# A change to a kernel

A Trainium2 kernel in Tile. Each change is traced through the code before it is run; then its result is given, and at the end why.

## The inputs

From the reference program:

~~~python
D_MODEL = 1024
BATCH = 1
SEQ = 512
DEPTH = 2
HEAD_DIM = 64
RET_HEADS = 4
DSA_HEADS = 4
DIL_HEADS = 8
RET_W = RET_HEADS * HEAD_DIM
DSA_W = DSA_HEADS * HEAD_DIM
DIL_W = DIL_HEADS * HEAD_DIM
D_MIX = RET_W + DSA_W + DIL_W
RET_CHUNK = 128
RET_ROPE_BASE = 10000.0
KV_LATENT = 128
IDX_HEADS = 8
IDX_DIM = 64
TOPK_MAX = 256
QUERY_BLOCK = 128
DIL_PATTERNS = ((128, 1), (512, 4), (2048, 16))
D_FF = 4 * D_MODEL
NORM_EPS = 1e-6
RET_COLS = 4 * RET_W
DSA_SIZES = (DSA_W, KV_LATENT, IDX_HEADS * IDX_DIM, IDX_DIM, IDX_HEADS)
DSA_COLS = sum(DSA_SIZES)
DIL_COLS = 3 * DIL_W
N_IN = RET_COLS + DSA_COLS + DIL_COLS
kernel_name = 'hymba_style_retention_dsa_dilated_hybrid'
_drawn_inputs = setup_inputs
def setup_inputs(seed: int = 0) -> dict:
    key = jax.random.key(seed)
    ks = jax.random.split(key, 12)
    f32 = jnp.float32
    def nrm(k, shape, scale):
        return jax.random.normal(k, shape, f32) * scale
    return {
        'x': nrm(ks[0], (BATCH, SEQ, D_MODEL), 1.0),
        'attn_norm_w': 1.0 + nrm(ks[1], (DEPTH, D_MODEL), 0.02),
        'w_in': nrm(ks[2], (DEPTH, D_MODEL, N_IN), D_MODEL ** -0.5),
        'ret_norm_w': 1.0 + nrm(ks[3], (DEPTH, RET_HEADS, HEAD_DIM), 0.02),
        'dsa_kv_norm_w': 1.0 + nrm(ks[4], (DEPTH, KV_LATENT), 0.02),
        'dsa_w_uk': nrm(ks[5], (DEPTH, KV_LATENT, DSA_W), KV_LATENT ** -0.5),
        'dsa_w_uv': nrm(ks[6], (DEPTH, KV_LATENT, DSA_W), KV_LATENT ** -0.5),
        'w_out': nrm(ks[7], (DEPTH, D_MIX, D_MODEL), D_MIX ** -0.5),
        'mlp_norm_w': 1.0 + nrm(ks[8], (DEPTH, D_MODEL), 0.02),
        'w_up': nrm(ks[9], (DEPTH, D_MODEL, D_FF), D_MODEL ** -0.5),
        'w_down': nrm(ks[10], (DEPTH, D_FF, D_MODEL), D_FF ** -0.5),
        'final_norm_w': 1.0 + nrm(ks[11], (D_MODEL,), 0.02),
    }
def setup_inputs(seed=0):
    import zlib
    import numpy as np
    out = dict(_drawn_inputs(seed))
    spreads = {}
    factors = {'ret_norm_w': 7.404, 'dsa_kv_norm_w': 8.0, 'final_norm_w': 2.838}
    for name, (base, spread) in spreads.items():
        noise = np.random.default_rng([zlib.crc32(name.encode()), seed]).standard_normal(out[name].shape)
        drawn = base * np.exp(spread * noise) if base else spread * noise
        out[name] = jnp.asarray(drawn.astype(out[name].dtype))
    for name, factor in factors.items():
        out[name] = (out[name] * factor).astype(out[name].dtype)
    return out
~~~

## The kernel

This version passes the check below.

~~~python
from contextlib import ExitStack
import numpy as np
import concourse.bass as bass
import concourse.tile as tile
from concourse import mybir
F32 = mybir.dt.float32
F32R = mybir.dt.float32r
AF = mybir.ActivationFunctionType
ALU = mybir.AluOpType
AX = mybir.AxisListType
PSUM = bass.MemoryType.PSUM
P = 128
S = 512
NT = S // P
D = 1024
KB = D // P
DEPTH = 2
HD = 64
D_FF = 4096
EPS = 1e-6
BIG = 1e30
SENT = -3.4028234663852886e38
N_SEL = 128
C_RET, C_DSA, C_DIL = 0, 1024, 1992
C_CKV, C_QI, C_KI = C_DSA + 256, C_DSA + 384, C_DSA + 896
UP = (0, 4, 1, 5, 2, 6, 3, 7)
PRODUCTS = (("P1", 0), ("P5", 3), ("P6", 4), ("P7", 5), ("P4", 2), ("P2", 1), ("P3", 6))
RAWB = 3
PB = 3
RWB = 3
FILL = 'q1 c,k1,q2,k2,q3,k3,s0 v,,s1'
RET = (2, 1, 2, 1, 0, 0, 2, 1, 2, 1, 0, 0, 0)
OFF = (0, 128, 384, 768)
W_IDX_SCALE = 8 ** -0.5 * 64 ** -0.5
O_ID = 0
O_DIL = O_ID + 128
O_CAUS = O_DIL + 512
O_CT = O_CAUS + 128
O_COS = O_CT + 128
O_SIN = O_COS + 128
O_SCL = O_SIN + 128
O_G = O_SCL + 8
O_PW = O_G + 2
N_CST = O_PW + 8
def constants():
    f = np.float32
    c = np.zeros((P, N_CST), f)
    i = np.arange(P)
    c[:, O_ID:O_ID + 128] = np.eye(P, dtype=f)
    for k in range(NT):
        d = k * P + i[:, None] - i[None, :]
        n = ((d >= 0) & (d <= 128)).astype(int) + ((d >= 0) & (d % 4 == 0)) + ((d >= 0) & (d % 16 == 0))
        m = np.where(n > 0, -np.log(np.maximum(n, 1)), BIG)
        o = O_DIL + (NT - 1 - k) * P
        c[:, o:o + P] = m.astype(f)
    d = i[:, None] - i[None, :]
    c[:, O_CAUS:O_CAUS + P] = np.where(d >= 0, 0.0, BIG)
    c[:, O_CT:O_CT + P] = (d <= 0)
    pos = np.arange(S, dtype=f)
    inv = f(10000.0) ** (-np.arange(32, dtype=f) / f(32))
    ang = pos[:, None] * inv[None, :]
    c[:, O_COS:O_COS + 128] = np.cos(ang).reshape(NT, P, 32).transpose(1, 0, 2).reshape(P, 128)
    c[:, O_SIN:O_SIN + 128] = np.sin(ang).reshape(NT, P, 32).transpose(1, 0, 2).reshape(P, 128)
    for h in range(4):
        lg = np.log(1.0 - 2.0 ** (-5.0 - h))
        c[:, O_SCL + h] = np.exp((i + 1.0) * lg)
        c[:, O_SCL + 4 + h] = 0.125 * np.exp(-(i + 1.0) * lg)
        c[(h % 2) * 64:(h % 2) * 64 + 64, O_G + h // 2] = np.exp(128.0 * lg)
    c[:, O_PW:O_PW + 8] = -0.5
    return c
def bc(ap, dims):
    return bass.AP(ap.tensor, ap.offset, [list(ap.ap[0])] + [list(d) for d in dims])
class Kern:
    UB = 5
    def __init__(self, nc, tc, ctx, A, out):
        self.nc, self.tc, self.A, self.out = nc, tc, A, out
        pool = self.pool
        self.p1 = pool(ctx, "const", 1)
        self.pact = pool(ctx, "act", 4)
        self.praw = pool(ctx, "raw", RAWB)
        self.pw = pool(ctx, "w", self.UB)
        self.pv = pool(ctx, "v", 4)
        self.pp = pool(ctx, "p", PB)
        self.psm = pool(ctx, "sm", 16)
        self.pmm = pool(ctx, "mm", 2, PSUM)
        self.pat = pool(ctx, "at", 4, PSUM)
        self.prt = pool(ctx, "rt", 2, PSUM)
        self.n = 0
        self.c = self.p1.tile([P, N_CST], F32, name="cst")
        nc.sync.dma_start(self.c, A["cst"])
        self.ident = self.c[:, O_ID:O_ID + 128]
        self.sv = self.p1.tile([P, 2, 4 * HD], F32R, name="sv")
        for z in range(4):
            nc.vector.tensor_scalar(self.sv[:, z // 2, (z % 2) * P:(z % 2 + 1) * P], self.ident, 0.0, None, op0=ALU.mult)
        self.dram = ctx.enter_context(tc.tile_pool(name="dram", bufs=1, space=bass.MemoryType.DRAM))
        self.xd = self.dram.tile([S, D], F32, name="xd")
        self.x = [None] * NT
    def pool(self, ctx, n, b, s=None):
        return ctx.enter_context(self.tc.tile_pool(name=n, bufs=b, space=s) if s else
                                 self.tc.tile_pool(name=n, bufs=b))
    def attention_pools(self, ctx, L):
        pool = lambda n, b: self.pool(ctx, "%s%d" % (n, L), b)
        self.pmix = pool("mix", 4)
        self.pk = pool("k", 2)
        self.ph = pool("ph", 2)
        self.pt = pool("pt", 2)
        self.psc = pool("sc", 1)
        self.prw = pool("rw", RWB)
    def t(self, pool, shape, dt, tag):
        self.n += 1
        return pool.tile(shape, dt, tag=tag, name=f"{tag}_{self.n}")
    def mm(self):
        return self.t(self.pmm, [P, 512], F32, "mm")
    def at(self):
        return self.t(self.pat, [P, 512], F32, "at")
    def work(self, dt=F32):
        return self.t(self.pp, [P, 512], dt, "P")
    def rwork(self, dt=F32):
        return self.t(self.prw, [P, 512], dt, "rw")
    def small(self):
        return self.t(self.psm, [P, 16], F32, "sm")[:, 0:8]
    def plan(self):
        A = self.A
        ch = []
        def tgroup(key, w, c0, kbs=(0, 2, 4, 6), r0=0):
            for k in kbs:
                ch.append((key + (k,), [w[r0 + k * P:r0 + (k + 2) * P, c0:c0 + 512].rearrange("(k p) c -> p k c", p=P)]))
        def wblocks(key, w, c0, n):
            for b in range(n) if isinstance(n, int) else n:
                ch.append((key + (b,), [w[:, c0 + b * P:c0 + (b + 1) * P].rearrange("(k p) c -> p k c", p=P)]))
        for L in range(DEPTH):
            wi, wo, wu, wd = A["w_in"][L], A["w_out"][L], A["w_up"][L], A["w_down"][L]
            tgroup((L, "rqk"), wi, 0)
            ch.append(((L, "ki"), [wi[:, C_KI:C_KI + 72].rearrange("(k p) c -> p k c", p=P)]))
            wblocks((L, "qi"), wi, C_QI, 4)
            tgroup((L, "rvg"), wi, 512)
            tgroup((L, "dv"), wi, C_DIL + 1024)
            for f in ["q0", "k0"] + FILL.replace(",", " ").split():
                if f == "c":
                    wblocks((L, "ckv"), wi, C_CKV, 1)
                elif f == "v":
                    ch.append(((L, "ukv"), [A["dsa_w_uk"][L], A["dsa_w_uv"][L]]))
                else:
                    n, c0 = {"q": ("dq", C_DIL), "k": ("dk", C_DIL + 512), "s": ("sq", C_DSA)}[f[0]]
                    wblocks((L, n, int(f[1])), wi, c0 + int(f[1]) * P, 1)
            for h in range(2):
                tgroup((L, "o", h), wo, h * 512, (4, 6))
            for h in range(2):
                tgroup((L, "o", h), wo, h * 512, (0, 2))
            for f in range(4):
                for b in UP:
                    wblocks((L, "up", f), wu, f * 1024, [b])
                for pr in PRODUCTS:
                    for g in range(2):
                        ch.append(((L, "dn", f, pr[0], g), None))
        self.chunks = ch
        self.units, self.raws = {}, {}
        self.nprep = self.ndma = 0
        for _ in range(RAWB):
            self.dma()
        for _ in range(self.UB):
            self.prep()
    def dma(self):
        if self.ndma >= len(self.chunks):
            return
        key, src = self.chunks[self.ndma]
        if src is None:
            self.ndma += 1
            self.dma()
            return
        raw = self.t(self.praw, [P, 1024], F32, "raw")
        o = 0
        for s in src:
            n = int(np.prod(s.shape[1:]))
            dst = raw[:, o:o + n]
            self.nc.sync.dma_start(dst.rearrange("p (k c) -> p k c", c=s.shape[2]) if len(s.shape) == 3 else dst, s)
            o += n
        self.raws[self.ndma] = raw[:, :o]
        self.ndma += 1
    def prep(self):
        if self.nprep >= len(self.chunks):
            return
        key = self.chunks[self.nprep][0]
        src = self.down_factor(*key[3:]) if key[1] == "dn" else self.raws.pop(self.nprep)
        n = src.shape[1]
        u = self.t(self.pw, [P, 2, 1024], F32R, "w")
        hi, lo = u[:, 0, :n], u[:, 1, :n]
        self.nc.scalar.copy(hi, src)
        on_dve = key[1] in ("dn", "rqk", "ki", "qi") or (key[1] == "up" and key[2:] not in ((0, 0), (0, 1), (0, 2)))
        eng = self.nc.vector if on_dve else self.nc.gpsimd
        eng.tensor_tensor(lo, src, hi.bitcast(F32), op=ALU.subtract)
        self.units[key] = u
        self.nprep += 1
        self.dma()
    def load_down(self, L, f):
        w = self.A["w_down"][L]
        self.B = {}
        for i, j in ((0, 0), (0, 1), (1, 1), (1, 0)):
            b = self.t(self.prd, [P, 4, 512], F32, "rd")
            r = f * 1024 + i * 512
            self.nc.sync.dma_start(b, w[r:r + 512, j * 512:(j + 1) * 512].rearrange("(k p) c -> p k c", p=P))
            self.B[i, j] = b
    def down_factor(self, key, g):
        B = {k: b[:, 2 * g:2 * g + 2, :].rearrange("p k c -> p (k c)") for k, b in self.B.items()}
        sub = lambda o, a, b: self.nc.vector.tensor_tensor(o, a, b, op=ALU.subtract)
        t = B[0, 0]
        if key == "P5":
            sub(t, B[0, 1], t)
        elif key == "P6":
            sub(t, B[1, 1], t)
        elif key == "P4":
            sub(t, B[1, 0], t)
        elif key == "P7":
            t = B[0, 1]
            sub(t, B[1, 1], t)
        elif key == "P2":
            t = B[1, 0]
        elif key == "P3":
            t = B[1, 1]
        return t
    def unit(self, key):
        return self.units[key]
    def done(self, n=1):
        for _ in range(n):
            self.prep()
    def wform(self, u, act, cols, ps, kstep=None, toks=(0, S)):
        ks = kstep or cols
        for k in range(KB):
            wh, wl = u[:, 0, k * ks:k * ks + cols], u[:, 1, k * ks:k * ks + cols]
            ah, al = (act[k // 2][:, j, k % 2, toks[0]:toks[1]] for j in range(2))
            for j, (a, b) in enumerate(((wh, ah), (wh, al), (wl, ah))):
                self.nc.tensor.matmul(ps[:cols, toks[0]:toks[1]], a, b, start=(k == 0 and j == 0),
                                      stop=(k == KB - 1 and j == 2))
    def tform(self, us, act, t, ps):
        n = 0
        tot = 3 * sum(len(ks) for _, ks in us)
        for u, ks in us:
            for i, k in enumerate(ks):
                wh, wl = u[:, 0, i * 512:(i + 1) * 512], u[:, 1, i * 512:(i + 1) * 512]
                ah, al = (act[k // 2][:, j, k % 2, t * P:(t + 1) * P] for j in range(2))
                for a, b in ((ah, wh), (ah, wl), (al, wh)):
                    self.nc.tensor.matmul(ps, a, b, start=(n == 0), stop=(n == tot - 1))
                    n += 1
    def tr(self, out, in_, n=P):
        self.nc.tensor.transpose(out, in_, self.ident[:n, :n])
    def norm_stats(self, t):
        nc = self.nc
        ss = self.small()
        for h in range(2):
            j = self.work()
            nc.scalar.activation(j, self.x[t][:, h * 512:(h + 1) * 512], AF.Square, scale=1.0 / 32,
                                 accum_out=ss[:, h:h + 1])
        v = self.small()
        nc.vector.scalar_tensor_tensor(v[:, 0:1], ss[:, 0:1], EPS, ss[:, 1:2], op0=ALU.add, op1=ALU.add)
        r = self.small()
        nc.gpsimd.tensor_tensor(r[:, 0:1], v[:, 0:1], self.c[:, O_PW:O_PW + 1], op=ALU.pow)
        return r
    def wbcast(self, src):
        wb = self.t(self.p1, [P, D], F32, "wb")
        self.nc.sync.dma_start(wb, src.partition_broadcast(P))
        return wb
    def norm(self, t, wb, act):
        nc = self.nc
        hn = [self.work(), None]
        nc.gpsimd.tensor_tensor(hn[0], self.x[t][:, 0:512], wb[:, 0:512], op=ALU.mult)
        r = self.norm_stats(t)
        for h in range(2):
            if h == 0:
                nc.vector.tensor_scalar(hn[0], hn[0], r[:, 0:1], None, op0=ALU.mult)
            else:
                hn[1] = self.work()
                nc.vector.scalar_tensor_tensor(hn[1], self.x[t][:, 512:1024], r[:, 0:1], wb[:, 512:1024],
                                               op0=ALU.mult, op1=ALU.mult)
            ps = self.at()
            for k in range(4):
                self.tr(ps[:, k * P:(k + 1) * P], hn[h][:, k * P:(k + 1) * P])
            psv = ps.rearrange("p (k c) -> p k c", k=4)
            for g in range(2):
                dst = act[h * 2 + g]
                hi = dst[:, 0, :, t * P:(t + 1) * P]
                nc.scalar.copy(hi, psv[:, 2 * g:2 * g + 2])
                nc.vector.tensor_tensor(dst[:, 1, :, t * P:(t + 1) * P], psv[:, 2 * g:2 * g + 2], hi.bitcast(F32),
                                        op=ALU.subtract)
    def act_tiles(self):
        return [self.act_part() for _ in range(4)]
    def mix_part(self):
        return self.t(self.pmix, [P, 2, 2, S], F32R, "mix")
    def act_part(self):
        return self.t(self.pact, [P, 2, 2, S], F32R, "act")
    def evac_q(self, ps, scale):
        nc = self.nc
        q = self.t(self.pk, [P, 2, S], F32R, "Q")
        for s in range(2):
            r, o = (slice(0, 64), slice(64, 128)) if s == 0 else (slice(64, 128), slice(0, 64))
            if scale == 1.0:
                nc.scalar.copy(q[r, s, :], ps[r, :])
                nc.vector.tensor_tensor(q[o, s, :], ps[r, :], q[r, s, :].bitcast(F32), op=ALU.subtract)
            else:
                nc.scalar.activation(q[r, s, :], ps[r, :], AF.Copy, scale=scale)
                nc.vector.scalar_tensor_tensor(q[o, s, :], ps[r, :], scale, q[r, s, :].bitcast(F32),
                                               op0=ALU.mult, op1=ALU.subtract)
        return q
    def evac_k(self, ps):
        nc = self.nc
        kh = self.t(self.pk, [P, 2, S], F32R, "KH")
        kl = self.t(self.pk, [P, S], F32R, "KL")
        for s in range(2):
            r, o = (slice(0, 64), slice(64, 128)) if s == 0 else (slice(64, 128), slice(0, 64))
            nc.scalar.copy(kh[r, s, :], ps[r, :])
            nc.scalar.dma_start(kh[o, s, :].bitcast(F32), kh[r, s, :].bitcast(F32))
            nc.vector.tensor_tensor(kl[r, :], ps[r, :], kh[r, s, :].bitcast(F32), op=ALU.subtract)
        return kh, kl
    def scores(self, ps, q, s, kh, sk, kl, qb):
        r = slice(0, 64) if s == 0 else slice(64, 128)
        w = (qb + 1) * P
        self.nc.tensor.matmul(ps[:, :w], q[:, s, qb * P:(qb + 1) * P], kh[:, sk, :w], start=True, stop=False)
        self.nc.tensor.matmul(ps[:, :w], q[r, s, qb * P:(qb + 1) * P], kl[r, :w], start=False, stop=True)
    def softmax(self, q, s, kh, kl, mask):
        nc = self.nc
        ph = self.t(self.ph, [P, 10 * P], F32, "ph")
        st = self.t(self.psm, [P, 16], F32, "sm")
        for grp in ((0, 2), (1,), (3,)):
            sc = self.at()
            o = 0
            for qb in grp:
                self.scores(sc[:, o:], q, s, kh, s, kl, qb)
                o += (qb + 1) * P
            o = 0
            for qb in grp:
                w = (qb + 1) * P
                p = ph[:, OFF[qb]:OFF[qb] + w]
                a, b, c = (st[:, 3 * qb + i:3 * qb + i + 1] for i in range(3))
                nc.vector.tensor_tensor_reduce(p, sc[:, o:o + w], mask(qb), 1.0, 3.0e38, ALU.add, ALU.min, a)
                nc.scalar.activation(p, p, AF.Exp, bias=a, scale=-1.0, accum_out=b)
                nc.vector.reciprocal(c, b)
                nc.gpsimd.tensor_scalar(p, p, c, 0.0, op0=ALU.mult, op1=ALU.add)
                o += w
        return ph
    def attn_v(self, ph, v):
        nc = self.nc
        acc = self.at()
        for grp in ((0,), (1, 3), (2,)):
            tp = self.at()
            o = 0
            for kb in grp:
                for qb in range(kb, NT):
                    i = OFF[qb] + kb * P
                    self.tr(tp[:, o:o + P], ph[:, i:i + P])
                    o += P
            pt = self.t(self.pt, [P, 2, S], F32R, "PT")
            nc.scalar.copy(pt[:, 0, :o], tp[:, :o])
            nc.vector.tensor_tensor(pt[:, 1, :o], tp[:, :o], pt[:, 0, :o].bitcast(F32), op=ALU.subtract)
            o = 0
            for kb in grp:
                w = (NT - kb) * P
                for j in range(2):
                    nc.tensor.matmul(acc[:, kb * P:], v(kb), pt[:, j, o:o + w], start=(kb == 0 and j == 0),
                                     stop=(kb == 2 and j == 1))
                o += w
        return acc
    def head_v(self, a, s):
        nc = self.nc
        if s == 0:
            a["tmp"], a["o"] = self.work(), self.work()
        tmp, o = a["tmp"], a["o"]
        r, z = (slice(0, 64), slice(64, 128)) if s == 0 else (slice(64, 128), slice(0, 64))
        acc = self.attn_v(a["p"][s], lambda b: a["v"](b, s))
        nc.scalar.copy(tmp[r, :], acc[z, :])
        nc.vector.tensor_tensor(o[r, :], acc[r, :], tmp[r, :], op=ALU.add)
        if s == 1:
            mix, kb = a["mix"]()
            hi = mix[:, 0, kb, :]
            nc.scalar.copy(hi, o)
            nc.gpsimd.tensor_tensor(mix[:, 1, kb, :], o, hi.bitcast(F32), op=ALU.subtract)
    def head_s(self, a, s):
        a["p"][s] = self.softmax(a["q"], s, *a["k"], a["mask"])
    def evac_v(self, ps, nh, v, raw_copy=False):
        nc = self.nc
        raw = self.work()
        n = nh * HD
        if raw_copy:
            nc.scalar.copy(raw[:, :n], ps[:, :n])
        pv = ps[:, :n].rearrange("p (g s c) -> p g s c", s=2, c=HD)
        vv = v.rearrange("p (g a c) -> p g a c", a=4, c=HD)
        hi = vv[:, :, 0::3, :]
        nc.scalar.copy(hi, pv)
        if raw_copy:
            nc.gpsimd.tensor_tensor(vv[:, :, 1:3, :], raw[:, :n].rearrange("p (g s c) -> p g s c", s=2, c=HD),
                                    hi.bitcast(F32), op=ALU.subtract)
        else:
            nc.vector.tensor_tensor(vv[:, :, 1:3, :], pv, hi.bitcast(F32), op=ALU.subtract)
    def dil_v(self, L, act):
        us = [(self.unit((L, "dv", k)), (k, k + 1)) for k in (0, 2, 4, 6)]
        self.vd = {}
        for t in range(NT):
            ps = self.mm()
            self.tform(us, act, t, ps)
            for g in range(2):
                if t % 2 == 0:
                    self.vd[g, t // 2] = self.t(self.pv, [P, 2, 512], F32R, "xv")
                self.evac_v(ps[:, g * 256:(g + 1) * 256], 4, self.vd[g, t // 2][:, t % 2, :], True)
        self.done(4)
    def indexer(self, L, act):
        nc = self.nc
        ps = self.mm()
        self.wform(self.unit((L, "ki")), act, 72, ps, 72)
        self.done()
        kh = self.t(self.pk, [P, 2, S], F32R, "KH")
        kl = self.t(self.pk, [P, S], F32R, "KL")
        for r in (slice(0, 64), slice(64, 128)):
            nc.scalar.copy(kh[r, 0, :], ps[0:64, :])
            nc.vector.tensor_tensor(kl[r, :], ps[0:64, :], kh[0:64, 0, :].bitcast(F32), op=ALU.subtract)
        wt = self.work()
        nc.scalar.activation(wt[0:8, :], ps[64:72, :], AF.Copy, scale=W_IDX_SCALE)
        tp = self.at()
        for t in range(NT):
            self.tr(tp[:, t * 8:t * 8 + 8], wt[0:8, t * P:(t + 1) * P], 8)
        w = self.t(self.psc, [P, 32], F32, "widx")
        nc.vector.tensor_copy(w, tp[:, 0:32])
        sc = {b: self.t(self.psc, [P, (b + 1) * P], F32, f"sc{b}") for b in (1, 2, 3)}
        for pr in range(4):
            ps = self.mm()
            self.wform(self.unit((L, "qi", pr)), act, P, ps)
            self.done()
            q = self.evac_q(ps, 1.0)
            for s in range(2):
                h = 2 * pr + s
                for b in (3, 2, 1):
                    n = (b + 1) * P
                    lp = self.at()
                    self.scores(lp, q, s, kh, 0, kl, b)
                    r = self.work()
                    nc.scalar.activation(r[:, :n], lp[:, :n], AF.Relu)
                    wh = w[:, b * 8 + h:b * 8 + h + 1]
                    if h == 0:
                        nc.vector.tensor_scalar(sc[b], r[:, :n], wh, None, op0=ALU.mult)
                    else:
                        nc.vector.scalar_tensor_tensor(sc[b], r[:, :n], wh, sc[b], op0=ALU.mult, op1=ALU.add)
        for b in (3, 2, 1):
            nc.vector.scalar_tensor_tensor(sc[b][:, b * P:], self.c[:, O_CAUS:O_CAUS + P], -1.0e8, sc[b][:, b * P:],
                                           op0=ALU.mult, op1=ALU.add)
        return sc
    def topk(self, sc, rounds):
        nc = self.nc
        for _ in range(rounds):
            for b in (3, 2, 1):
                m = self.t(self.pk, [P, 8], F32, "top%d" % b)
                nc.vector.max(m, sc[b])
                nc.vector.match_replace(sc[b], m, sc[b], SENT)
    def bias(self, sc):
        for b in (3, 2, 1):
            self.nc.vector.tensor_scalar(sc[b], sc[b], SENT, BIG, op0=ALU.not_equal, op1=ALU.mult)
    def ret_qk(self, L, act):
        nc = self.nc
        us = [(self.unit((L, "rqk", k)), (k, k + 1)) for k in (0, 2, 4, 6)]
        self.rt = [self.t(self.pmix, [P, 2, 1024], F32, "mix") for _ in range(2)]
        v4 = lambda a: a.rearrange("p (h s c) -> p h s c", s=2, c=32)
        for t in (2, 3, 0, 1):
            ps = self.mm()
            self.tform(us, act, t, ps)
            t1, t2 = self.work(), self.work()
            cos = self.c[:, O_COS + t * 32:O_COS + t * 32 + 32]
            sin = self.c[:, O_SIN + t * 32:O_SIN + t * 32 + 32]
            nc.vector.tensor_tensor(t1.rearrange("p (a c) -> p a c", c=32), ps.rearrange("p (a c) -> p a c", c=32),
                                    bc(cos, [[0, 16], [1, 32]]), op=ALU.mult)
            for s in range(2):
                nc.vector.tensor_tensor(v4(t2)[:, :, s, :], v4(ps)[:, :, 1 - s, :],
                                        bc(sin, [[0, 8], [1, 32]]), op=ALU.mult)
            r = self.rt[t // 2][:, t % 2, 0:512]
            nc.gpsimd.tensor_tensor(v4(r)[:, :, 0, :], v4(t1)[:, :, 0, :], v4(t2)[:, :, 0, :], op=ALU.subtract)
            nc.gpsimd.tensor_tensor(v4(r)[:, :, 1, :], v4(t1)[:, :, 1, :], v4(t2)[:, :, 1, :], op=ALU.add)
            scl = self.c[:, O_SCL:O_SCL + 8]
            nc.gpsimd.tensor_tensor(r.rearrange("p (h c) -> p h c", c=HD), r.rearrange("p (h c) -> p h c", c=HD),
                                    bc(scl, [[1, 8], [0, HD]]), op=ALU.mult)
        self.done(4)
    def ret_vg(self, L, act):
        us = [(self.unit((L, "rvg", k)), (k, k + 1)) for k in (0, 2, 4, 6)]
        for t in range(NT):
            ps = self.mm()
            self.tform(us, act, t, ps)
            self.nc.scalar.copy(self.rt[t // 2][:, t % 2, 512:1024], ps)
        self.done(4)
    def ret_tile(self, L, t, mix):
        nc = self.nc
        if t == 0:
            self.rnw = self.t(self.psc, [P, 2], F32, "rnw")
            nc.sync.dma_start(self.rnw, self.A["ret_norm_w"][L].rearrange("(g s) d -> (s d) g", s=2))
        rt = self.rt[t // 2][:, t % 2]
        v = self.t(self.psc, [P, 512], F32R, "rv")
        v3 = v.rearrange("p (h a c) -> p h a c", a=2, c=HD)
        pv = rt[:, 512:768].rearrange("p (h c) -> p h c", c=HD)
        nc.scalar.copy(v3[:, :, 0, :], pv)
        nc.gpsimd.tensor_tensor(v3[:, :, 1, :], pv, v3[:, :, 0, :].bitcast(F32), op=ALU.subtract)
        tp = self.t(self.prt, [P, 512], F32, "rt")
        for b in range(4):
            self.tr(tp[:, b * P:(b + 1) * P], rt[:, b * P:(b + 1) * P])
        qk = self.t(self.psc, [P, 2, 4, P], F32R, "rT")
        tv = tp.rearrange("p (b c) -> p b c", c=P)
        nc.scalar.copy(qk[:, 0], tv)
        nc.vector.tensor_tensor(qk[:, 1], tv, qk[:, 0].bitcast(F32), op=ALU.subtract)
        pt = self.t(self.psc, [P, 2, 4, P], F32R, "rP")
        for s in range(2):
            r = slice(0, 64) if s == 0 else slice(64, 128)
            sp = self.t(self.prt, [P, 512], F32, "rt")
            for pr in range(2):
                o = sp[:, pr * P:(pr + 1) * P]
                for j, (a, b) in enumerate(((0, 0), (0, 1), (1, 0))):
                    nc.tensor.matmul(o, qk[r, a, 2 + pr, :], qk[r, b, pr, :], start=(j == 0), stop=(j == 2))
            pm = self.rwork()
            pm3 = pm[:, 0:256].rearrange("p (h c) -> p h c", c=P)
            nc.vector.tensor_tensor(pm3, sp[:, 0:256].rearrange("p (h c) -> p h c", c=P),
                                    bc(self.c[:, O_CT:O_CT + P], [[0, 2], [1, P]]), op=ALU.mult)
            nc.scalar.copy(pt[:, 0, s::2, :], pm3)
            nc.gpsimd.tensor_tensor(pt[:, 1, s::2, :], pm3, pt[:, 0, s::2, :].bitcast(F32), op=ALU.subtract)
        yield
        op = self.t(self.prt, [P, 512], F32, "rt")
        seq = []
        for pr in range(2):
            for h in (2 * pr, 2 * pr + 1):
                seq += [(op[:, h * P:(h + 1) * P], pt[:, 0, h, :], v[:, h * P:(h + 1) * P]),
                        (op[:, h * P:h * P + HD], pt[:, 1, h, :], v[:, h * P:h * P + HD])]
            if t > 0:
                seq += [(op[:, pr * 256:(pr + 1) * 256], qk[:, j, pr, :], self.sv[:, pr, :]) for j in range(2)]
        for j, (o, a, b) in enumerate(seq):
            nc.tensor.matmul(o, a, b, start=(j == 0), stop=(j == len(seq) - 1))
        if t < NT - 1:
            kk = self.rwork(F32R).rearrange("p (a c) -> p a c", a=2)
            nc.scalar.copy(kk[:, 0], rt[:, 256:512])
            nc.gpsimd.tensor_tensor(kk[:, 1], rt[:, 256:512], kk[:, 0].bitcast(F32), op=ALU.subtract)
            kp = self.t(self.prt, [P, 512], F32, "rt")
            for pr in range(2):
                o = kp[:, pr * 256:(pr + 1) * 256]
                for j in range(2):
                    nc.tensor.matmul(o, kk[:, j, pr * P:(pr + 1) * P], v[:, pr * 256:(pr + 1) * 256],
                                     start=(j == 0), stop=(j == 1))
            if t == 0:
                self.st = self.t(self.psc, [P, 2, HD], F32, "st")
                ns = self.st
            else:
                ns = self.rwork()[:, 0:P].rearrange("p (g c) -> p g c", c=HD)
            for s in range(2):
                r = slice(0, 64) if s == 0 else slice(64, 128)
                src = kp[r, :].rearrange("p (g b c) -> p g b c", g=2, b=4)[:, :, 2 * s:2 * s + 2, :]
                nc.vector.tensor_reduce(ns[r], src.rearrange("p g a c -> p g c a"), axis=AX.X, op=ALU.add)
            st = self.st
            if t > 0:
                nc.vector.tensor_tensor(st, st, ns, op=ALU.add)
            nc.vector.tensor_tensor(st, st, bc(self.c[:, O_G:O_G + 2], [[1, 2], [0, HD]]), op=ALU.mult)
            for s in range(2):
                r, o = (slice(0, 64), 0) if s == 0 else (slice(64, 128), 2 * HD)
                hi, lo = self.sv[r, :, o:o + HD], self.sv[r, :, o + HD:o + 2 * HD]
                nc.scalar.copy(hi, st[r])
                nc.vector.tensor_tensor(lo, st[r], hi.bitcast(F32), op=ALU.subtract)
        ow = self.rwork()
        o, w = ow[:, 0:256], ow[:, 256:512]
        o3 = o.rearrange("p (h c) -> p h c", c=HD)
        nc.vector.tensor_reduce(o3, op.rearrange("p (h a c) -> p h c a", a=2, c=HD), axis=AX.X, op=ALU.add)
        mu = self.t(self.psm, [P, 8], F32, "rsm")
        nc.vector.tensor_reduce(mu[:, 0:4], o3, axis=AX.X, op=ALU.add)
        nc.vector.tensor_scalar(mu[:, 4:8], mu[:, 0:4], 1.0 / HD, None, op0=ALU.mult)
        nc.vector.tensor_tensor(o3, o3, bc(mu[:, 4:8], [[1, 4], [0, HD]]), op=ALU.subtract)
        nc.gpsimd.tensor_tensor(w, o, o, op=ALU.mult)
        var = self.t(self.psm, [P, 8], F32, "rsm")
        nc.vector.tensor_reduce(var[:, 0:4], w.rearrange("p (h c) -> p h c", c=HD), axis=AX.X, op=ALU.add)
        nc.vector.tensor_scalar(var[:, 0:4], var[:, 0:4], 1.0 / HD, EPS, op0=ALU.mult, op1=ALU.add)
        nc.gpsimd.tensor_tensor(var[:, 4:8], var[:, 0:4], self.c[:, O_PW:O_PW + 4], op=ALU.pow)
        nc.vector.tensor_tensor(o3, o3, bc(var[:, 4:8], [[1, 4], [0, HD]]), op=ALU.mult)
        nc.scalar.activation(w, rt[:, 768:1024], AF.Exp, scale=-1.0)
        nc.gpsimd.tensor_scalar(w, w, 1.0, 1.0, op0=ALU.mult, op1=ALU.add)
        nc.vector.reciprocal(w, w)
        nc.gpsimd.tensor_tensor(w, rt[:, 768:1024], w, op=ALU.mult)
        nc.gpsimd.tensor_tensor(o, o, w, op=ALU.mult)
        yield
        tp = self.t(self.prt, [P, 512], F32, "rt")
        for b in range(2):
            self.tr(tp[:, b * P:(b + 1) * P], o[:, b * P:(b + 1) * P])
            c = tp[:, b * P:(b + 1) * P]
            hi = mix[:, 0, b, t * P:(t + 1) * P]
            nc.scalar.activation(hi, c, AF.Copy, scale=self.rnw[:, b:b + 1])
            nc.vector.scalar_tensor_tensor(mix[:, 1, b, t * P:(t + 1) * P], c, self.rnw[:, b:b + 1], hi.bitcast(F32),
                                           op0=ALU.mult, op1=ALU.subtract)
        yield
    def latent(self, L, act):
        nc = self.nc
        ps = self.proj((L, "ckv", 0), act)
        kw = self.small()
        nc.sync.dma_start(kw[:, 0:1], self.A["dsa_kv_norm_w"][L].rearrange("(p o) -> p o", o=1))
        c = self.work()
        nc.scalar.copy(c, ps)
        tp = self.at()
        for t in range(NT):
            self.tr(tp[:, t * P:(t + 1) * P], c[:, t * P:(t + 1) * P])
        ss = self.small()
        junk = self.work()
        for t in range(NT):
            nc.scalar.activation(junk[:, 0:P], tp[:, t * P:(t + 1) * P], AF.Square, scale=P ** -0.5,
                                 accum_out=ss[:, t:t + 1])
        nc.vector.tensor_scalar(ss[:, 0:4], ss[:, 0:4], EPS, None, op0=ALU.add)
        nc.gpsimd.tensor_tensor(ss[:, 4:8], ss[:, 0:4], self.c[:, O_PW:O_PW + 4], op=ALU.pow)
        cn = self.work()
        nc.vector.tensor_tensor(cn.rearrange("p (t c) -> p t c", c=P), tp.rearrange("p (t c) -> p t c", c=P),
                                bc(ss[:, 4:8], [[1, 4], [0, P]]), op=ALU.mult)
        tp = self.at()
        for t in range(NT):
            self.tr(tp[:, t * P:(t + 1) * P], cn[:, t * P:(t + 1) * P])
        ct = self.t(self.psc, [P, 2, S], F32R, "ct")
        nc.scalar.activation(ct[:, 0], tp, AF.Copy, scale=kw[:, 0:1])
        nc.vector.scalar_tensor_tensor(ct[:, 1], tp, kw[:, 0:1], ct[:, 0].bitcast(F32), op0=ALU.mult,
                                       op1=ALU.subtract)
        self.ct = ct
    def latent_kv(self, L):
        nc = self.nc
        ct = self.ct
        u = self.unit((L, "ukv"))
        self.vs, ks = [], []
        for t in range(NT):
            ps = self.mm()
            ah, al = ct[:, 0, t * P:(t + 1) * P], ct[:, 1, t * P:(t + 1) * P]
            for j, (a, b) in enumerate(((ah, 0), (ah, 1), (al, 0))):
                nc.tensor.matmul(ps[:, 0:256], a, u[:, b, 256:512], start=(j == 0), stop=(j == 2))
            if t % 2 == 0:
                self.vs.append(self.t(self.psc, [P, 2, 512], F32R, "vs%d" % (t // 2)))
            self.evac_v(ps, 4, self.vs[t // 2][:, t % 2, :])
        for pr in range(2):
            ps = self.mm()
            for j, (a, b) in enumerate(((0, 0), (0, 1), (1, 0))):
                nc.tensor.matmul(ps, u[:, a, pr * P:(pr + 1) * P], ct[:, b], start=(j == 0), stop=(j == 2))
            ks.append(self.evac_k(ps))
        self.done()
        return ks
    def proj(self, key, act, cols=P):
        ps = self.mm()
        self.wform(self.unit(key), act, cols, ps, cols)
        self.done()
        return ps
    def dil_pair(self, L, pr, act):
        vd = self.vd
        def mix():
            if pr % 2 == 0:
                self.md[pr // 2] = self.mix_part()
            return self.md[pr // 2], pr % 2
        return {"p": {}, "mix": mix, "mask": lambda qb: self.c[:, O_DIL + (NT - 1 - qb) * P:O_DIL + 512],
                "v": lambda b, s: vd[pr // 2, b // 2][:, b % 2, (2 * (pr % 2) + s) * P:(2 * (pr % 2) + s + 1) * P]}
    def dsa_pair(self, L, pr, act, sc):
        def mix():
            if pr % 2 == 0:
                self.ms = self.mix_part()
            return self.ms, pr
        return {"p": {}, "mix": mix, "mask": lambda qb: self.c[:, O_CAUS:O_CAUS + P] if qb == 0 else sc[qb],
                "v": lambda b, s: self.vs[b // 2][:, b % 2, (2 * pr + s) * P:(2 * pr + s + 1) * P]}
    def load_x(self, t, src):
        self.x[t] = self.t(self.pv, [P, D], F32, "xv")
        self.nc.sync.dma_start(self.x[t], src[t * P:(t + 1) * P, :])
    def add_x(self, t, h, ps, eng=None):
        xs = self.x[t][:, h * 512:(h + 1) * 512]
        (eng or self.nc.vector).tensor_tensor(xs, xs, ps, op=ALU.add)
    def attention(self, L, act):
        nc = self.nc
        A = self.A
        self.ret_qk(L, act)
        sc = self.indexer(L, act)
        self.ret_vg(L, act)
        self.topk(sc, 4)
        self.dil_v(L, act)
        m0 = self.mix_part()
        self.md = [None, None]
        heads = [self.dil_pair(L, p, act) for p in range(4)] + [self.dsa_pair(L, p, act, sc) for p in range(2)]
        def q_of(a, key):
            a["q"] = self.evac_q(self.proj(key, act), -0.125)
        def k_of(a, key):
            a["k"] = self.evac_k(self.proj(key, act))
        def kv_of():
            ks = self.latent_kv(L)
            heads[4]["k"], heads[5]["k"] = ks
        def ret():
            for t in range(NT):
                yield from self.ret_tile(L, t, m0)
        rets = ret()
        q_of(heads[0], (L, "dq", 0, 0))
        k_of(heads[0], (L, "dk", 0, 0))
        steps = {"c": lambda: self.latent(L, act), "v": kv_of}
        for p in range(4):
            steps["q%d" % p] = lambda p=p: q_of(heads[p], (L, "dq", p, 0))
            steps["k%d" % p] = lambda p=p: k_of(heads[p], (L, "dk", p, 0))
        for p in range(2):
            steps["s%d" % p] = lambda p=p: q_of(heads[4 + p], (L, "sq", p, 0))
        fill = [f.split() for f in FILL.split(",")]
        def out_part(h, t, ks, last=False):
            ps = self.mm()
            self.tform([(self.unit((L, "o", h, k)), (k, k + 1)) for k in ks], mix, t, ps)
            self.add_x(t, h, ps)
        wo = [(h, t) for h in range(2) for t in range(NT)]
        hold = wo[7:]
        mix = None
        for h in range(13):
            if h < 12:
                if h == 8:
                    self.bias(sc)
                self.head_s(heads[h // 2], h % 2)
            for f in fill.pop(0) if fill else ():
                steps[f]()
            if h == 9:
                for t in range(NT):
                    self.load_x(t, self.xd if L else A["x"])
                mix = [m0, None] + self.md
            if h >= 9:
                for _ in range(2):
                    if wo and wo[0] not in hold:
                        out_part(*wo.pop(0), (4, 6))
                        if wo[0] == (1, 0):
                            self.done(2)
            if h:
                self.head_v(heads[(h - 1) // 2], (h - 1) % 2)
            for _ in range(RET[h]):
                next(rets, None)
            if h < 6:
                self.topk(sc, 2)
        mix[1] = self.ms
        wb = self.wbcast(A["mlp_norm_w"][L])
        nact = self.act_tiles()
        out_part(1, 3, (4, 6))
        self.done(2)
        for t in range(NT):
            for h in range(2):
                out_part(h, t, (0, 2))
            self.norm(t, wb, nact)
        self.done(4)
        return nact
    def mlp(self, L, act):
        nc = self.nc
        with ExitStack() as ctx:
            pu = self.pool(ctx, "u%d" % L, 1)
            self.prd = self.pool(ctx, "rd%d" % L, 4)
            pst = self.pool(ctx, "us%d" % L, 3)
            psp = self.pool(ctx, "up%d" % L, 3)
            psu = self.pool(ctx, "ust%d" % L, 1)
            U = pu.tile([P, 2, 7, 4, 256], F32R, name="U%d" % L)
            for f in range(4):
                self.load_down(L, f)
                pre = []
                if f == 0:
                    for b in range(2):
                        pre.append(self.mm())
                        self.wform(self.unit((L, "up", f, UP[b])), act, P, pre[b], toks=(0, 3 * P))
                pair = []
                for i, b in enumerate(UP):
                    if i < len(pre):
                        ps = pre[i]
                        self.wform(self.unit((L, "up", f, b)), act, P, ps, toks=(3 * P, S))
                    else:
                        ps = self.mm()
                        self.wform(self.unit((L, "up", f, b)), act, P, ps)
                    self.done()
                    r = self.work()
                    nc.scalar.activation(r, ps, AF.Relu)
                    s = self.t(pst, [P, 512], F32, "s")
                    nc.gpsimd.tensor_tensor(s, r, r, op=ALU.mult)
                    pair.append(s.rearrange("p (h c) -> p h c", c=256))
                    if i % 2 == 0:
                        continue
                    (a, d), pair, j = pair, [], i // 2
                    st = self.t(psu, [P, 4, 256], F32, "st")
                    tt = nc.gpsimd.tensor_tensor
                    tt(st[:, 0], a[:, 1], d[:, 1], op=ALU.add)
                    tt(st[:, 1], st[:, 0], a[:, 0], op=ALU.subtract)
                    tt(st[:, 2], a[:, 0], a[:, 1], op=ALU.subtract)
                    tt(st[:, 3], d[:, 0], st[:, 1], op=ALU.subtract)
                    for src, k, n in ((a[:, 0:1], 0, 1), (d, 1, 2), (st, 3, 4)):
                        hi, lo = U[:, 0, k:k + n, j, :], U[:, 1, k:k + n, j, :]
                        nc.scalar.copy(hi, src)
                        nc.vector.tensor_tensor(lo, src, hi.bitcast(F32), op=ALU.subtract)
                last = f == 3
                nact = None
                if last:
                    wb = self.wbcast(self.A["attn_norm_w"][L + 1] if L + 1 < DEPTH else self.A["final_norm_w"])
                    if L + 1 < DEPTH:
                        nact = self.act_tiles()
                def finish(t):
                    if not last:
                        return
                    if nact is None:
                        self.final(t, wb)
                    else:
                        self.norm(t, wb, nact)
                        nc.sync.dma_start(self.xd[t * P:(t + 1) * P, :], self.x[t])
                part = {}
                for key, fac in PRODUCTS:
                    us = [self.unit((L, "dn", f, key, g)) for g in range(2)]
                    for p in range(2):
                        ps = self.at()
                        n = 0
                        for k in range(4):
                            wh, wl = (us[k // 2][:, j, (k % 2) * 512:(k % 2 + 1) * 512] for j in range(2))
                            ah, al = (U[:, j, fac, k, p * P:(p + 1) * P] for j in range(2))
                            for a, b in ((ah, wh), (ah, wl), (al, wh)):
                                nc.tensor.matmul(ps, a, b, start=(n == 0), stop=(n == 11))
                                n += 1
                        lo, hi = p, 2 + p
                        if key == "P1":
                            part[p] = self.t(psp, [P, 512], F32, "u")
                            nc.scalar.copy(part[p], ps)
                            self.add_x(lo, 0, part[p], nc.gpsimd)
                        elif key == "P5":
                            self.add_x(lo, 1, ps)
                            self.add_x(hi, 1, ps)
                        elif key in ("P6", "P7"):
                            u = self.t(psp, [P, 512], F32, "u")
                            nc.vector.tensor_tensor(u, ps, part[p], op=ALU.add)
                            part[p] = u
                            if key == "P6":
                                self.add_x(lo, 1, u, nc.gpsimd)
                            else:
                                self.add_x(hi, 0, u, nc.gpsimd)
                                self.add_x(hi, 1, u, nc.gpsimd)
                        elif key == "P4":
                            self.add_x(hi, 0, ps)
                        elif key == "P2":
                            self.add_x(lo, 0, ps)
                            if p == 1:
                                finish(2)
                        else:
                            self.add_x(lo, 1, ps)
                            if p == 0:
                                finish(3)
                            else:
                                finish(0)
                                finish(1)
                    self.done(2)
        return nact
    def final(self, t, wb):
        nc = self.nc
        r = self.norm_stats(t)
        for h in range(2):
            o = self.work()
            nc.vector.scalar_tensor_tensor(o, self.x[t][:, h * 512:(h + 1) * 512], r[:, 0:1],
                                           wb[:, h * 512:(h + 1) * 512], op0=ALU.mult, op1=ALU.mult)
            nc.sync.dma_start(self.out[t * P:(t + 1) * P, h * 512:(h + 1) * 512], o)
    def run(self):
        nc = self.nc
        for t in range(NT):
            self.load_x(t, self.A["x"])
        wb = self.wbcast(self.A["attn_norm_w"][0])
        self.plan()
        act = self.act_tiles()
        for t in range(NT):
            self.norm(t, wb, act)
        for L in range(DEPTH):
            with ExitStack() as ctx:
                self.attention_pools(ctx, L)
                act = self.attention(L, act)
            act = self.mlp(L, act)
def hybrid_kernel(tc, A, out):
    with ExitStack() as ctx:
        k = Kern(tc.nc, tc, ctx, A, out)
        k.run()
_INS = ['x', 'attn_norm_w', 'w_in', 'ret_norm_w', 'dsa_kv_norm_w', 'dsa_w_uk', 'dsa_w_uv', 'w_out',
        'mlp_norm_w', 'w_up', 'w_down', 'final_norm_w']
def kernel(**inputs):
    import concourse.bacc as bacc
    from concourse.bass_utils import run_bass_kernel_spmd
    nc = bacc.Bacc("TRN2", target_bir_lowering=False, num_devices=1, dynamic_dma_scratch_size=1024)
    arrays, A = {}, {}
    data = {n: np.ascontiguousarray(inputs[n]) for n in _INS}
    data['x'] = data['x'].reshape(S, D)
    data['cst'] = constants()
    for n, a in data.items():
        arrays[f"in_{n}_dram"] = a
        A[n] = nc.dram_tensor(f"in_{n}_dram", a.shape, mybir.dt.from_np(a.dtype), kind="ExternalInput").ap()
    out = nc.dram_tensor("out_0_dram", (S, D), F32, kind="ExternalOutput").ap()
    with tile.TileContext(nc, schedule_with_timeline_sim=True) as tc:
        hybrid_kernel(tc, A, out)
    r = run_bass_kernel_spmd(nc, [arrays], core_ids=[0])
    return r.results[0]["out_0_dram"].reshape(1, S, D)
~~~

## The check

Each version is built for the chip and then run in the instruction-level simulator with its race detector on. The run must end, and the outputs must be finite and agree with the reference within bounds. A version can fail by a data race, a semaphore race, a deadlock, NaN or inf, wrong values, a read of memory that it has not written, or a refusal by the build. The simulator fills memory that was never written with NaN and refuses most reads of bytes that still belong to an earlier tile. Tile gives a tile its slot at its first write; tiles of one tag take their slots in the order in which the code first writes them, while other ready work may be reordered; a deadlock over slots is found when the kernel is built.

## Change 1, to the kernel above

~~~diff
--- before.py
+++ after.py
@@ -28,20 +28,27 @@
 RAWB = 3
 PB = 3
 RWB = 3
+SK = 1
+PHB = 2
+PTB = 2
+MMB, ATB, RTB = 2, 4, 2
+SCT, TPT, ACT_ = 'at', 'at', 'at'
+XB = {}
 FILL = 'q1 c,k1,q2,k2,q3,k3,s0 v,,s1'
 RET = (2, 1, 2, 1, 0, 0, 2, 1, 2, 1, 0, 0, 0)
 OFF = (0, 128, 384, 768)
 W_IDX_SCALE = 8 ** -0.5 * 64 ** -0.5
 O_ID = 0
-O_DIL = O_ID + 128
+O_SCL = O_ID + 128
+O_G = O_SCL + 8
+O_PW = O_G + 2
+N_C0 = O_PW + 8
+O_DIL = N_C0
 O_CAUS = O_DIL + 512
 O_CT = O_CAUS + 128
 O_COS = O_CT + 128
 O_SIN = O_COS + 128
-O_SCL = O_SIN + 128
-O_G = O_SCL + 8
-O_PW = O_G + 2
-N_CST = O_PW + 8
+N_CST = O_SIN + 128
 def constants():
     f = np.float32
     c = np.zeros((P, N_CST), f)
@@ -82,16 +89,13 @@
         self.pv = pool(ctx, "v", 4)
         self.pp = pool(ctx, "p", PB)
         self.psm = pool(ctx, "sm", 16)
-        self.pmm = pool(ctx, "mm", 2, PSUM)
-        self.pat = pool(ctx, "at", 4, PSUM)
-        self.prt = pool(ctx, "rt", 2, PSUM)
+        self.pmm = pool(ctx, "mm", MMB, PSUM)
+        self.pat = pool(ctx, "at", ATB, PSUM)
+        self.prt = pool(ctx, "rt", RTB, PSUM)
         self.n = 0
         self.c = self.p1.tile([P, N_CST], F32, name="cst")
-        nc.sync.dma_start(self.c, A["cst"])
         self.ident = self.c[:, O_ID:O_ID + 128]
         self.sv = self.p1.tile([P, 2, 4 * HD], F32R, name="sv")
-        for z in range(4):
-            nc.vector.tensor_scalar(self.sv[:, z // 2, (z % 2) * P:(z % 2 + 1) * P], self.ident, 0.0, None, op0=ALU.mult)
         self.dram = ctx.enter_context(tc.tile_pool(name="dram", bufs=1, space=bass.MemoryType.DRAM))
         self.xd = self.dram.tile([S, D], F32, name="xd")
         self.x = [None] * NT
@@ -102,8 +106,8 @@
         pool = lambda n, b: self.pool(ctx, "%s%d" % (n, L), b)
         self.pmix = pool("mix", 4)
         self.pk = pool("k", 2)
-        self.ph = pool("ph", 2)
-        self.pt = pool("pt", 2)
+        self.ph = pool("ph", PHB)
+        self.pt = pool("pt", PTB)
         self.psc = pool("sc", 1)
         self.prw = pool("rw", RWB)
     def t(self, pool, shape, dt, tag):
@@ -156,10 +160,6 @@
         self.chunks = ch
         self.units, self.raws = {}, {}
         self.nprep = self.ndma = 0
-        for _ in range(RAWB):
-            self.dma()
-        for _ in range(self.UB):
-            self.prep()
     def dma(self):
         if self.ndma >= len(self.chunks):
             return
@@ -243,11 +243,11 @@
                     n += 1
     def tr(self, out, in_, n=P):
         self.nc.tensor.transpose(out, in_, self.ident[:n, :n])
-    def norm_stats(self, t):
+    def norm_stats(self, t, junk=None):
         nc = self.nc
         ss = self.small()
         for h in range(2):
-            j = self.work()
+            j = self.work() if junk is None else junk
             nc.scalar.activation(j, self.x[t][:, h * 512:(h + 1) * 512], AF.Square, scale=1.0 / 32,
                                  accum_out=ss[:, h:h + 1])
         v = self.small()
@@ -259,18 +259,19 @@
         wb = self.t(self.p1, [P, D], F32, "wb")
         self.nc.sync.dma_start(wb, src.partition_broadcast(P))
         return wb
-    def norm(self, t, wb, act):
+    def norm(self, t, wb, act, first=False, junk=None):
         nc = self.nc
         hn = [self.work(), None]
-        nc.gpsimd.tensor_tensor(hn[0], self.x[t][:, 0:512], wb[:, 0:512], op=ALU.mult)
-        r = self.norm_stats(t)
+        if not first:
+            nc.gpsimd.tensor_tensor(hn[0], self.x[t][:, 0:512], wb[:, 0:512], op=ALU.mult)
+        r = self.norm_stats(t, junk)
         for h in range(2):
-            if h == 0:
+            if h == 0 and not first:
                 nc.vector.tensor_scalar(hn[0], hn[0], r[:, 0:1], None, op0=ALU.mult)
             else:
-                hn[1] = self.work()
-                nc.vector.scalar_tensor_tensor(hn[1], self.x[t][:, 512:1024], r[:, 0:1], wb[:, 512:1024],
-                                               op0=ALU.mult, op1=ALU.mult)
+                hn[h] = hn[h] or self.work()
+                nc.vector.scalar_tensor_tensor(hn[h], self.x[t][:, h * 512:(h + 1) * 512], r[:, 0:1],
+                                               wb[:, h * 512:(h + 1) * 512], op0=ALU.mult, op1=ALU.mult)
             ps = self.at()
             for k in range(4):
                 self.tr(ps[:, k * P:(k + 1) * P], hn[h][:, k * P:(k + 1) * P])
@@ -692,26 +693,26 @@
         wo = [(h, t) for h in range(2) for t in range(NT)]
         hold = wo[7:]
         mix = None
-        for h in range(13):
+        for h in range(12 + SK):
             if h < 12:
                 if h == 8:
                     self.bias(sc)
                 self.head_s(heads[h // 2], h % 2)
             for f in fill.pop(0) if fill else ():
                 steps[f]()
-            if h == 9:
+            if h == 8 + SK:
                 for t in range(NT):
                     self.load_x(t, self.xd if L else A["x"])
                 mix = [m0, None] + self.md
-            if h >= 9:
+            if h >= 8 + SK:
                 for _ in range(2):
                     if wo and wo[0] not in hold:
                         out_part(*wo.pop(0), (4, 6))
                         if wo[0] == (1, 0):
                             self.done(2)
-            if h:
-                self.head_v(heads[(h - 1) // 2], (h - 1) % 2)
-            for _ in range(RET[h]):
+            if h >= SK:
+                self.head_v(heads[(h - SK) // 2], (h - SK) % 2)
+            for _ in range(RET[h] if h < 13 else 0):
                 next(rets, None)
             if h < 6:
                 self.topk(sc, 2)
@@ -772,6 +773,7 @@
                 last = f == 3
                 nact = None
                 if last:
+                    junk = self.t(psu, [P, 4, 256], F32, "st")[:, 0:2].rearrange("p a c -> p (a c)")
                     wb = self.wbcast(self.A["attn_norm_w"][L + 1] if L + 1 < DEPTH else self.A["final_norm_w"])
                     if L + 1 < DEPTH:
                         nact = self.act_tiles()
@@ -779,7 +781,7 @@
                     if not last:
                         return
                     if nact is None:
-                        self.final(t, wb)
+                        self.final(t, wb, pst, junk)
                     else:
                         self.norm(t, wb, nact)
                         nc.sync.dma_start(self.xd[t * P:(t + 1) * P, :], self.x[t])
@@ -827,23 +829,38 @@
                                 finish(1)
                     self.done(2)
         return nact
-    def final(self, t, wb):
-        nc = self.nc
-        r = self.norm_stats(t)
+    def final(self, t, wb, pool, junk):
+        nc = self.nc
+        xs = self.t(pool, [P, 512], F32, "s")
+        nc.gpsimd.tensor_tensor(xs, self.x[t][:, 0:512], wb[:, 0:512], op=ALU.mult)
+        r = self.norm_stats(t, junk)
         for h in range(2):
             o = self.work()
-            nc.vector.scalar_tensor_tensor(o, self.x[t][:, h * 512:(h + 1) * 512], r[:, 0:1],
-                                           wb[:, h * 512:(h + 1) * 512], op0=ALU.mult, op1=ALU.mult)
+            if h == 0:
+                nc.scalar.activation(o, xs, AF.Copy, scale=r[:, 0:1])
+            else:
+                nc.vector.scalar_tensor_tensor(o, self.x[t][:, 512:], r[:, 0:1], wb[:, 512:], op0=ALU.mult, op1=ALU.mult)
             nc.sync.dma_start(self.out[t * P:(t + 1) * P, h * 512:(h + 1) * 512], o)
     def run(self):
         nc = self.nc
-        for t in range(NT):
-            self.load_x(t, self.A["x"])
+        self.load_x(2, self.A["x"])
+        nc.sync.dma_start(self.c[:, :N_C0], self.A["cst"][:, :N_C0])
         wb = self.wbcast(self.A["attn_norm_w"][0])
         self.plan()
+        self.dma()
+        self.load_x(3, self.A["x"])
+        self.dma()
+        self.dma()
+        self.load_x(0, self.A["x"])
+        self.load_x(1, self.A["x"])
+        nc.sync.dma_start(self.c[:, N_C0:], self.A["cst"][:, N_C0:])
+        for z in range(4):
+            nc.vector.tensor_scalar(self.sv[:, z // 2, (z % 2) * P:(z % 2 + 1) * P], self.ident, 0.0, None, op0=ALU.mult)
         act = self.act_tiles()
-        for t in range(NT):
-            self.norm(t, wb, act)
+        PRE = (1, 1, 2, 1)
+        for t, n in zip((2, 3, 0, 1), PRE):
+            self.norm(t, wb, act, t == 2)
+            self.done(n)
         for L in range(DEPTH):
             with ExitStack() as ctx:
                 self.attention_pools(ctx, L)
~~~

### Trace

1. The diff, hunk by hunk.
 - Constants: `SK`, `PHB`, `PTB`, `MMB, ATB, RTB`, `SCT, TPT, ACT_` and `XB` are added. The `O_*` columns are reordered and `N_C0` is introduced.
 - `__init__`: PSUM counts become names. The `cst` DMA and the `sv` zeroing leave.
 - `attention_pools`: `ph` and `pt` counts become names.
 - `plan`: the preloading loops leave.
 - `norm_stats`, `norm`: a `junk` operand and a `first` path (tag "P").
 - `attention`: literals become `SK`, and `RET[h]` is guarded.
 - `mlp`: a `junk` tile from `psu`, tag "st".
 - `final`: `xs` from `pst`, tag "s"; the first half is scaled on ScalarE.
 - `run`: new DMA order, token order 2, 3, 0, 1, and `done` calls interleaved.

2. Column layout. `O_ID` 0, `O_SCL` 128, `O_G` 136, `O_PW` 138, `N_C0` 146, `O_DIL` 146, `O_CAUS` 658, `O_CT` 786, `O_COS` 914, `O_SIN` 1042, `N_CST` 1170. Before, 128+512+4·128+18 is also 1170. `constants()` fills by name, so host and device agree. The `sin` block ends at 1170 exactly, and the dilated mask slice ends at `O_DIL + 512` = 658, where the causal block starts.

3. Pool counts and loop constants. `MMB, ATB, RTB = 2, 4, 2` equals the old PSUM numbers, eight banks in all. `PHB` and `PTB` are 2. With `SK = 1`, `range(12 + SK)` is 13 trips, `8 + SK` is 9, and `h >= SK` equals `if h`. Trip 0 skips `head_v`; trip 6 calls it for index 5; trip 12 for index 11. `RET[h] if h < 13` reads the same thirteen entries. `SCT`, `TPT`, `ACT_` and `XB` have no reader.

4. Who writes `cst` before its readers? `self.c[:, :N_C0]` is loaded after `load_x(2, ...)`, and `self.c[:, N_C0:]` later in `run`. The early readers are `ident` (0 to 128) and `self.c[:, O_PW:O_PW + 1]` (138), both inside 0 to 146. The `sv` zeroing reads `self.ident` and follows that DMA in code. The first reader beyond 146 is `ret_qk` with `cos`, after both DMAs. The two writes touch disjoint columns of one tile, and Tile draws the read-after-write waits from the tile's accesses. All 1170 columns are covered.

5. Is `sv` complete before use? Four writes `self.sv[:, z // 2, (z % 2) * P:...]` cover 2 × 256 columns. The first matmul on `self.sv[:, pr, :]` comes at `t > 0` in `ret_tile`, far later in code. The identity is finite, so the product with 0.0 is zero, not NaN. Closed.

6. Weight stream counts. `plan` sets `self.nprep = self.ndma = 0` and issues nothing. `run` then calls `self.dma()` three times, so `raws` holds 0, 1, 2 and `ndma` is 3, filling the three "raw" slots. Next come the `done` calls. After t=2, `done(1)`: prep pops raw 0, writes unit 0, then DMA 3 needs slot 0. That slot's readers are `nc.scalar.copy(hi, src)` and the subtraction into `lo`, both already issued, so it is released. After t=3: prep 1, DMA 4. After t=0: preps 2 and 3, DMAs 5 and 6. After t=1: prep 4, DMA 7. `PRE` sums to 5, equal to `UB`, so `nprep` is 5 and `ndma` is 8, the state the old `plan` left. Units 0 to 4 are four `rqk` and `ki`, so `self.unit((L, "rqk", k))` finds its keys. The sixth "w" write still comes in `ret_qk`'s `done(4)`, after the `tform` readers of unit 0.

7. Could a queued load block the ones the norms need? The four `load_x` calls, `wb` and both `cst` parts precede DMA 3 in the code, and none waits on a raw slot. For its raw slot, DMA 3 waits only on preparation of raw 0, which needs no norm result. No cycle.

8. `norm` with `first` True, t=2. `hn[0]` is created but not written. `norm_stats` writes j0 and j1, then `scalar_tensor_tensor(hn[h], ...)` writes hn0, and h=1 writes hn1. Slots go by first write: j0 in 0, j1 in 1, hn0 in 2, and hn1 takes slot 0, whose only accessor, the Square, is earlier. `hn[h] = hn[h] or self.work()` keeps the existing tile for h=0 if the tile object is truthy, and makes one for h=1; an object without a length or truth method is true in Python, and one with a length would have 128 rows. If it were false a fresh tile would only replace an unwritten one. For t=3, 0, 1, `first` is False: hn0 is written by GpSimd, scaled, and `hn[1]` comes through the else branch with columns 512 to 1024, as before. The value is x·r·wb in either path.

9. Token order. `dst[:, 0, :, t * P:(t + 1) * P]` is indexed by token block, so order 2, 3, 0, 1 covers all four. `x[2], x[3], x[0], x[1]` fill the four "xv" slots; later "xv" users wait for the last norm's readers, which are all issued before `dil_v`.

10. `junk`. It is made at f=3 after the "st" tiles. For L=0 `self.norm(t, wb, nact)` passes none, so it is never written; since the slot comes at the first write, it takes none. (`evac_v` without `raw_copy` also leaves its `raw` unwritten.) For L=1 the Square writes [128, 512], matching `[:, 0:2]` of [128, 4, 256] flattened. The single slot waits for the last pair's readers, the copies and subtractions into `U`, all issued before the products. Eight Squares overwrite it on ScalarE, tracked as write-after-write; nobody reads it, and columns 2 to 4 stay unread.

11. `final`. `xs` takes "s" slots: tokens 2, 3, 0 use three and token 1 reuses the first after the ScalarE activation that reads it. Earlier "s" readers end in the up loop. `tensor_tensor` on GpSimd has SBUF operands only, legal. `AF.Copy` with a [P, 1] scale is supported: the Trainium skill on ScalarE lists scale as immediate or per-partition pointer. The result is (x·wb)·r. `self.x[t][:, 512:]` and `wb[:, 512:]` are both 512 wide. `finish(2)` comes after P4, the last addition to block 2 with p=0; block 0 and 1 finish after P3. The `o` tiles in "P" recycle after their output DMA.

12. Space. `junk` and `xs` reuse existing tags and sizes; nothing grows.

13. Weighing. No fault was found. The riskiest new access is the split `cst` load with the early `O_PW` and `ident` reads; it closes on `N_C0 = O_PW + 8`. The next riskiest, the weight count, closes on `PRE` summing to `UB`. A pass is forecast.

Verdict before the run: it passes the check (chance of passing: 94 in 100).

### Result

The version passed the check.

## Why change 1 passed

A near version deadlocked:

~~~text
DeadlockException: Deadlock detected!
Tile wb_946_5429 (needed by I-5430, InstDMACopy from kernel.py::266) is waiting for a slot of tag 'wb' of pool 'const' (bufs=1); all of that tag's slots are held by wb_549_2900.
Tile rv_427_2231 (needed by I-2232, InstTensorCopy from kernel.py::498) is waiting for a slot of tag 'rv' of pool 'sc0' (bufs=1); all of that tag's slots are held by rv_298_1609.
Tile rt_308_1659 (needed by I-1660, InstMatmult from kernel.py::540) is waiting for a slot of tag 'rt' of pool 'rt' (bufs=1); all of that tag's slots are held by rt_306_1643.
[cut]
~~~

From that version to this one (the hunks that bear on the fault; 11 others are left out):

~~~diff
--- before.py
+++ after.py
@@ -32,5 +32,5 @@
 PHB = 2
 PTB = 2
-MMB, ATB, RTB = 2, 5, 1
+MMB, ATB, RTB = 2, 4, 2
 SCT, TPT, ACT_ = 'at', 'at', 'at'
 XB = {}
~~~

The place that could most easily break is the "rt" pool in `ret_tile`, kept right by `MMB, ATB, RTB = 2, 4, 2`. In the near version it has one slot.

The message names `rt_308_1659` waiting on `rt_306_1643`. From 306 the tile numbers run `op`, `kk`, `kp`. Twelve `seq` matmuls, `kk` with its copy and subtraction, and the `kp` tile lead exactly to 1659. Eight matmuls, the t = 0 count, would not. So this is a tile with t > 0, by inference t = 1, since the same cycle would stop t = 1 before any later tile.

There `ns = self.rwork()...` takes tag "rw" before `ow = self.rwork()`. The rule, from the task's statement about Tile, is that tiles of one tag are first written in code order. `op` is released by the reduce into `o3`, the first write of `ow`. That waits for `ns`, which reads `kp`, and `kp` waits for `op`'s slot. Three "rw" slots do not help, because the order binds.

`rv_427_2231` is a consequence: `rv_298_1609` is still needed by the `kp` matmuls. The "wb" line is likely also downstream.

With two slots `kp` takes the other one, freed once the second `sp` has been multiplied into `pm`. `ns`, then `ow`, then follow. The passing kernel had 2 as well.

On a chip. No chip run of this version is shown, and a pass in the simulator leaves that open.

The trace in hindsight. The forecast was right. Step 3 decided the point the near version shows: it recounts `MMB, ATB, RTB = 2, 4, 2` as the old PSUM numbers, eight banks. It closed by that equality and did not follow `op`, `kp`, `ns` and `ow`, so the reason two "rt" slots are needed stayed unstated. Steps 4 and 6 check the split `cst` load and the preload count; 146, 1170, five preparations and eight DMA positions all recount. The pass agrees with step 8, which found `hn[h] or self.work()` harmless whichever way the tile tests, though it does not show which, and with step 10's unwritten `junk` tile, as far as the build and simulator go.

To carry over. When a PSUM pool's slot count is changed, look for two tiles of that tag live together, and check whether the first one's release writes a tile that must follow, in another tag's order, a tile computed from the second.
